# A change to a kernel

A Trainium2 kernel in Tile. Each change is traced through the code before it is run; then its result is given, and at the end why.

## The inputs

From the reference program:

~~~python
D_MODEL = 1024
BATCH = 1
SEQ = 256
DEPTH = 1
HEAD_DIM = 64
N_HEADS_DSA = 8
N_HEADS_MOBA = 8
N_IDX_HEADS = 4
IDX_DIM = 64
DSA_TOPK = 256
MOBA_BLOCK = 256
MOBA_TOPK = 3
N_BUCKETS = 32
MAX_DISTANCE = 128
D_FF = 2816
Q_BLOCK = 128
MOBA_Q_CHUNK = 32
EPS = 1e-6
W_DSA = N_HEADS_DSA * HEAD_DIM
W_MOBA = N_HEADS_MOBA * HEAD_DIM
W_IDX_Q = N_IDX_HEADS * IDX_DIM
SPLIT_SIZES = (W_DSA, W_DSA, W_DSA, W_MOBA, W_MOBA, W_MOBA, W_IDX_Q, IDX_DIM, N_IDX_HEADS, 2 * D_MODEL)
SPLIT_POINTS = tuple(int(v) for v in np.cumsum(SPLIT_SIZES)[:-1])
D_IN = int(sum(SPLIT_SIZES))
DEPTH_2 = 2
N_MIXERS = 2
N_MLA_LAYERS = (DEPTH_2 + 1) // 2
N_SB_LAYERS = DEPTH_2 // 2
BLOCK_Q = 128
MLA_HEADS = 8
MLA_Q_LORA = 384
MLA_KV_LORA = 256
MLA_NOPE = 128
MLA_ROPE = 64
MLA_V = 128
ROPE_THETA = 10000.0
POS_OFFSET_MAX = 4096
SB_HEADS = 8
SB_HEAD_DIM = D_MODEL // SB_HEADS
MEM_LEN = 256
MEM_HEADS = 4
MEM_HEAD_DIM = 128
D_FF_2 = 4 * D_MODEL
NEG_BIG = -1e30
_drawn_inputs = setup_inputs
def setup_inputs(seed=0):
    out = dict(first_inputs(seed))
    for name, value in second_inputs(seed + 1).items():
        if name != "x":
            out[name + "_2"] = value
    return out
def setup_inputs(seed=0):
    import zlib
    import numpy as np
    out = dict(_drawn_inputs(seed))
    spreads = {}
    factors = {'ffn1_norm': 3.446,
     'mix_norm': 3.247,
     'b_gate': 6.108,
     'q_norm_dsa': 8.0,
     'k_norm_dsa': 8.0,
     'q_norm_moba': 8.0,
     'k_norm_moba': 8.0,
     'ffn2_norm': 6.235,
     'rel_bias': 3.632,
     'norm_mix_2': 4.822,
     'norm_cross_2': 8.0,
     'norm_mem_2': 8.0,
     'norm_final_2': 7.877,
     'mla_g_q_2': 8.0,
     'mla_g_kv_2': 8.0,
     'norm_mlp_2': 8.0}
    for name, (base, spread) in spreads.items():
        noise = np.random.default_rng([zlib.crc32(name.encode()), seed]).standard_normal(out[name].shape)
        drawn = base * np.exp(spread * noise) if base else spread * noise
        out[name] = __import__('jax').numpy.asarray(drawn.astype(out[name].dtype))
    for name, factor in factors.items():
        out[name] = (out[name] * factor).astype(out[name].dtype)
    return out
~~~

## The kernel

This version passes the check below. Parts that the changes do not touch are left out, as marked.

~~~python
import math
from collections import deque
from contextlib import ExitStack
import numpy as np
import concourse.bass as bass
from concourse import mybir
FT = mybir.dt.float32
FR = mybir.dt.float32r
I32 = mybir.dt.int32
AF = mybir.ActivationFunctionType
OP = mybir.AluOpType
AX = mybir.AxisListType
EPS = 1e-6
BIG = -1e38
NEG = -1e30
GONE = -3e38
D = 1024
DFF = 2816
DMLP = 4096
NW = 4
PIECE = 1024
NRAW = 5
WARM = 50
class Arena:
    def __init__(self, tile, elems, slot):
        self.tile = tile
        self.SLOT = slot // 32
        self.n = elems // 32
        self.free_at = [0] * self.n
        self.used = [False] * self.n
        self.clock = 0
        self.live = 0
    def alloc(self, elems):
        n = -(-elems // 32)
        best = None
        for o in range(0, self.n - n + 1, self.SLOT if n >= self.SLOT else 4):
            if any(self.used[o:o + n]):
                continue
            s0 = o // self.SLOT * self.SLOT
            fresh = 0 if n >= self.SLOT else not any(self.used[s0:s0 + self.SLOT])
            key = (fresh, max(self.free_at[o:o + n]))
            if best is None or key < best[:2]:
                best = (*key, o)
        assert best is not None, f"arena is full: {n * 32} wanted, {self.live * 32} of {self.n * 32} live"
        o = best[2]
        for i in range(o, o + n):
            self.used[i] = True
        self.live += n
        return Buf(self, o, n, elems)
class Buf:
    def __init__(self, arena, o, n, elems):
        self.arena, self.o, self.n = arena, o, n
        self.ap = arena.tile[:, o * 32:o * 32 + elems]
    def v(self, pat=None, **kw):
        return self.ap if pat is None else self.ap.rearrange(pat, **kw)
    def free(self):
        a = self.arena
        a.clock += 1
        for i in range(self.o, self.o + self.n):
            a.used[i] = False
            a.free_at[i] = a.clock
        a.live -= self.n
class Banks:
    def __init__(self, tiles):
        self.tiles = tiles
        self.free_list = deque(range(len(tiles)))
    def alloc(self):
        assert self.free_list, "no PSUM bank"
        return Bank(self, self.free_list.popleft())
class Bank:
    def __init__(self, pool, i):
        self.pool, self.i = pool, i
        self.ap = pool.tiles[i]
    def free(self):
        self.pool.free_list.append(self.i)
class Block:
    pass
class Stream:
    def __init__(self, nc, raw, high, low, plan):
        self.nc, self.raw, self.high, self.low = nc, raw, high, low
        self.plan = plan
        self.pieces = [(b, o, src, shape) for b, (_, ps) in enumerate(plan) for (o, src, shape) in ps]
        self.loaded = 0
        self.split_piece = 0
        self.prepared = 0
        self.taken = 0
        self.free_slots = deque(range(NW))
        self.slots = {}
    def load(self, n):
        for _ in range(n):
            self._load()
    def start(self, n):
        for _ in range(n):
            self._prep()
    def _raw(self, j, shape):
        n = int(np.prod(shape))
        ap = self.raw[:, (j % NRAW) * PIECE:(j % NRAW) * PIECE + n]
        if len(shape) == 2:
            ap = ap.rearrange("p (a b) -> p a b", a=shape[0])
        return ap
    def _load(self):
        j = self.loaded
        if j < len(self.pieces):
            _, _, src, shape = self.pieces[j]
            self.nc.sync.dma_start(self._raw(j, shape), src)
            self.loaded += 1
    def _prep(self):
        b = self.prepared
        s = self.free_slots.popleft()
        self.slots[b] = s
        while self.split_piece < len(self.pieces) and self.pieces[self.split_piece][0] == b:
            j = self.split_piece
            _, o, _, shape = self.pieces[j]
            n = int(np.prod(shape))
            r = self._raw(j, (n,))
            h = self.high[:, s * 2048 + o:s * 2048 + o + n]
            lo = self.low[:, s * 2048 + o:s * 2048 + o + n]
            self.nc.scalar.activation(h, r, AF.Copy)
            self.nc.vector.tensor_sub(lo, r, h.bitcast(FT))
            self.split_piece += 1
            self._load()
        self.prepared += 1
    def next(self, key):
        assert self.plan[self.taken][0] == key, (self.plan[self.taken][0], key)
        b = self.taken
        self.taken += 1
        blk = Block()
        s = self.slots.pop(b)
        n = max(o + int(np.prod(sh)) for o, _, sh in self.plan[b][1])
        hi = self.high[:, s * 2048:s * 2048 + n]
        lo = self.low[:, s * 2048:s * 2048 + n]
        blk.h, blk.l = hi, lo
        def view(pat, **kw):
            return hi.rearrange(pat, **kw), lo.rearrange(pat, **kw)
        def done():
            self.free_slots.append(s)
            while self.free_slots and self.prepared < len(self.plan):
                self._prep()
        blk.view, blk.done = view, done
        return blk
def row_view(w, r0, nk, c0, n):
    ncol = w.shape[-1]
    return bass.AP(tensor=w.tensor, offset=w.offset + r0 * ncol + c0, ap=[[ncol, 128], [128 * ncol, nk], [1, n]])
def blk_rows(w, r0, nk, c0, n):
    step = max(1, PIECE // n)
    ps = []
    for k in range(0, nk, step):
        m = min(step, nk - k)
        ps.append((k * n, row_view(w, r0 + k * 128, m, c0, n), (m, n)))
    return ps
def col_blocks(key, w, c0, n, nk=8):
    return [(key, blk_rows(w, k * 128, min(4, nk - k), c0, n)) for k in range(0, nk, 4)]
def make_plan(a):
    plan = []
    def ffn(key, gu, down, n):
        gu, down = gu[0], down[0]
        def U(c):
            for k in (0, 4):
                plan.append((key + "u", [(0, row_view(gu, k * 128, 4, c * 256, 256), (4, 256)),
                                         (1024, row_view(gu, k * 128, 4, DFF + c * 256, 256), (4, 256))]))
        def Dn(c):
            plan.append((key + "d", blk_rows(down, c * 256, 2, 0, 1024)))
        for c in range(n):
            U(c)
            if c >= 2:
                Dn(c - 2)
        Dn(n - 2)
        Dn(n - 1)
    def mlp(key, wi, wo):
        for c in range(9):
            if c < 8:
                plan.extend(col_blocks(key + "u", wi, c * 512, 512))
            if c >= 1:
                for k in (0, 2):
                    plan.append((key + "d", blk_rows(wo, ((c - 1) * 4 + k) * 128, 2, 0, 1024)))
    def rows_out(key, w, nk):
        for k in range(0, nk, 2):
            plan.append((key, blk_rows(w, k * 128, 2, 0, 1024)))
    def cross(key, i):
        plan.extend(col_blocks(key + "q", a["xa_w_q_2"][i], 0, 512))
        if i:
            for c in (0, 256):
                plan.append((key + "k", blk_rows(a["xa_w_kv_2"][i], 0, 8, c, 256)))
        plan.extend(col_blocks(key + "v", a["xa_w_kv_2"][i], 512, 512))
        rows_out(key + "o", a["xa_w_o_2"][i], 4)
# ... lines 186 to 209 left out
    def uq_part(k, h0, nh, c0, n):
        return bass.AP(tensor=uq.tensor, offset=uq.offset + k * 128 * 1536 + h0 * 192 + c0,
                       ap=[[1536, 128], [192, nh], [1, n]])
# ... lines 213 to 230 left out
    def __init__(self, width):
        self.width = width
        self.queue = deque()
        self.active = []
    def add(self, *gens):
        self.queue.extend(gens)
# ... lines 237 to 252 left out
    def drain(self):
        while self.queue or self.active:
            self.step()
def fused_kernel(ctx, tc, a, out):
    nc = tc.nc
    PE, ACT, DVE, POOL = nc.tensor, nc.scalar, nc.vector, nc.gpsimd
    ctx.enter_context(tc.manual_schedule())
    sb = ctx.enter_context(tc.tile_pool(name="sb", bufs=1))
    psp = ctx.enter_context(tc.tile_pool(name="ps", bufs=1, space=bass.MemoryType.PSUM))
    drp = ctx.enter_context(tc.tile_pool(name="dr", bufs=1, space=bass.MemoryType.DRAM))
    raw = sb.tile([128, NRAW * PIECE], FT, name="raw")
    wh = sb.tile([128, NW * 2048], FR, name="wh")
    wl = sb.tile([128, NW * 2048], FR, name="wl")
    hres = sb.tile([128, 2, D], FT, name="hres")
    gain = sb.tile([128, D], FT, name="gain")
    FRN = 12416
    FTN = 14720
    fr_tile = sb.tile([128, FRN], FR, name="fr_tile")
    ft_tile = sb.tile([128, FTN], FT, name="ft_tile")
    fr = Arena(fr_tile, FRN, 2048)
    ft = Arena(ft_tile, FTN, 1024)
    banks = Banks([psp.tile([128, 512], FT, name=f"bank{i}") for i in range(8)])
    identf = sb.tile([128, 128], FT, name="identf")
    identr = sb.tile([128, 128], FR, name="identr")
    mhalf = sb.tile([128, 8], FT, name="mhalf")
    cmask = sb.tile([128, 256], FT, name="cmask")
    tri = sb.tile([128, 128], FT, name="tri")
    mones = sb.tile([128, 128], FT, name="mones")
    smask = sb.tile([128, 128], FR, name="smask")
    hgain = sb.tile([128, 4], FT, name="hgain")
    cq = sb.tile([128, 2, 64], FT, name="cq")
    sq = sb.tile([128, 2, 64], FT, name="sq")
    ck = sb.tile([128, 2, 64], FT, name="ck")
    sk = sb.tile([128, 2, 64], FT, name="sk")
    bvec = drp.tile([16, 512], FT, name="bvec")
    bskew = drp.tile([16, 128 * 385], FT, name="bskew")
    def bcast_row(src, n, off=0):
        return bass.AP(tensor=src.tensor, offset=src.offset + off, ap=[[0, 128], [1, n]])
    W = Stream(nc, raw, wh, wl, make_plan(a))
    nc.sync.dma_start(hres[:, 0, 0:512], a["x"][0, 0:128, 0:512])
    nc.sync.dma_start(hres[:, 0, 512:1024], a["x"][0, 0:128, 512:1024])
    nc.sync.dma_start(gain, bcast_row(a["ffn1_norm"], D))
    W.load(2)
    nc.sync.dma_start(hres[:, 1, :], a["x"][0, 128:256, :])
    W.load(NRAW - 2)
    jp = ft.alloc(128)
    POOL.iota(jp.ap.bitcast(I32), pattern=[[1, 128]], base=0, channel_multiplier=-1)
    DVE.tensor_scalar(identf, jp.ap.bitcast(I32), 0.0, None, op0=OP.is_equal)
    DVE.memset(mhalf, -0.5)
    DVE.tensor_scalar(identr, jp.ap.bitcast(I32), 0.0, None, op0=OP.is_equal)
    def small_loads():
        for i, nm in enumerate(("q_norm_dsa", "k_norm_dsa", "q_norm_moba", "k_norm_moba")):
            g = a[nm]
            for s in range(2):
                POOL.dma_start(hgain[s * 64:(s + 1) * 64, i:i + 1],
                               bass.AP(tensor=g.tensor, offset=g.offset, ap=[[1, 64], [1, 1]]))
        DVE.memset(rb.ap[0:64], NEG)
        POOL.dma_start(rb.ap[0:32], a["rel_bias"])
        POOL.dma_start(oh.ap[0:33], a["onehot"])
        POOL.dma_start(pi.ap.bitcast(I32), bass.AP(tensor=a["positions_2"].tensor, offset=a["positions_2"].offset,
                                                   ap=[[1, 128], [128, 2]]))
        POOL.dma_start(fi.ap, bcast_row(a["inv_freq"], 32))
    rb, oh, pi, fi = ft.alloc(16), ft.alloc(384), ft.alloc(2), ft.alloc(32)
    def late_consts():
        DVE.memset(cmask[:, 0:128], 0.0)
        DVE.tensor_scalar(cmask[:, 128:256], jp.ap.bitcast(I32), 0.0, BIG, op0=OP.is_gt, op1=OP.mult)
        DVE.tensor_scalar(tri, jp.ap.bitcast(I32), 0.0, -1.0, op0=OP.is_le, op1=OP.mult)
        DVE.memset(mones, -1.0)
        DVE.tensor_scalar(smask, jp.ap.bitcast(I32), 0.0, NEG, op0=OP.is_le, op1=OP.mult)
        jp.free()
        for i in (0, 2):
            POOL.tensor_scalar(hgain[:, i:i + 1], hgain[:, i:i + 1], 0.125, None, op0=OP.mult)
        p = banks.alloc()
        PE.matmul(p.ap[0:16, 0:384], rb.ap[0:33], oh.ap[0:33], start=True, stop=True)
        bs = ft.alloc(384)
        ACT.activation(bs.ap[0:16], p.ap[0:16, 0:384], AF.Copy)
        p.free()
        POOL.dma_start(bvec[:, 0:384], bs.ap[0:16])
        POOL.dma_start(bass.AP(tensor=bskew.tensor, offset=bskew.offset, ap=[[128 * 385, 16], [385, 128], [1, 383]]),
                       bass.AP(tensor=bvec.tensor, offset=bvec.offset, ap=[[512, 16], [0, 128], [1, 383]]))
        rb.free()
        oh.free()
# ... lines 335 to 341 left out
        scale = 192.0 ** -0.5
# ... lines 343 to 346 left out
        kk, rr, tr = ft.alloc(64), ft.alloc(64), ft.alloc(64)
# ... lines 348 to 365 left out
        for b in (pi, fi, pf, ang, kk, rr, tr):
            b.free()
    def load_gain(src, off=0):
        POOL.dma_start(gain, bcast_row(src, D, off))
    def mm3(o, ah, al, bh, bl, first, last):
        PE.matmul(o, ah, bh, start=first, stop=False)
        PE.matmul(o, ah, bl, start=False, stop=False)
        PE.matmul(o, al, bh, start=False, stop=last)
    class Pair:
        def __init__(self, nk):
            self.nk = nk
            self.bh, self.bl = fr.alloc(nk * 256), fr.alloc(nk * 256)
            self.h = self.bh.v("p (t k c) -> p t k c", t=2, k=nk)
            self.l = self.bl.v("p (t k c) -> p t k c", t=2, k=nk)
        def st(self, t, k):
            return self.h[:, t, k, :], self.l[:, t, k, :]
        def both(self, k):
            return self.h[:, :, k, :], self.l[:, :, k, :]
        def put(self, t, k0, nk, src):
            h, lo = self.h[:, t, k0:k0 + nk, :], self.l[:, t, k0:k0 + nk, :]
            s = src.rearrange("p (k c) -> p k c", k=nk)
            ACT.activation(h, s, AF.Copy)
            DVE.tensor_sub(lo, s, h.bitcast(FT))
        def free(self):
            self.bh.free()
            self.bl.free()
    class Norm:
        def __init__(self, t, x, dst):
            self.t, self.x, self.dst = t, x, dst
            self.ss = ft.alloc(4)
            self.xn = ft.alloc(D)
        def square(self, n):
            s = slice(n * 512, (n + 1) * 512)
            ACT.activation(self.xn.ap[:, s], self.x[:, s], AF.Square, scale=1.0 / 32,
                           accum_out=self.ss.ap[:, n:n + 1])
        def scale(self):
            s = self.ss.ap
            POOL.tensor_scalar(s[:, 2:3], s[:, 0:1], s[:, 1:2], EPS, op0=OP.add, op1=OP.add)
            POOL.tensor_tensor(s[:, 3:4], s[:, 2:3], mhalf[:, 0:1], op=OP.pow)
            for n in range(2):
                c = slice(n * 512, (n + 1) * 512)
                DVE.scalar_tensor_tensor(self.xn.ap[:, c], self.x[:, c], s[:, 3:4], gain[:, c],
                                         op0=OP.mult, op1=OP.mult)
        def tr(self):
            for n in range(2):
                p = banks.alloc()
                for j in range(4):
                    k = n * 4 + j
                    PE.transpose(p.ap[:, j * 128:(j + 1) * 128], self.xn.ap[:, k * 128:(k + 1) * 128], identf)
                self.dst.put(self.t, n * 4, 4, p.ap)
                p.free()
            self.xn.free()
            self.ss.free()
    class Boundary:
        def __init__(self, factor, next_gain, dst=None):
            self.factor, self.next_gain = factor, next_gain
            self.dst = dst
            self.norms = [None, None]
            self.release = None
        def resid(self, t, n, bank):
            s = slice(n * 512, (n + 1) * 512)
            DVE.scalar_tensor_tensor(hres[:, t, s], bank.ap, self.factor, hres[:, t, s], op0=OP.mult, op1=OP.add)
            bank.free()
        def square(self, t, n):
            if self.norms[t] is None:
                if self.dst is None:
                    self.dst = Pair(8)
                self.norms[t] = Norm(t, hres[:, t, :], self.dst)
            self.norms[t].square(n)
        def scale(self, t):
            self.norms[t].scale()
            if t == 1 and self.next_gain is not None:
                self.next_gain()
        def tr(self, t):
            self.norms[t].tr()
            if t == 1 and self.release:
                self.release()
    def final_rows(blks, lhs, t, n, bank, start, mid=None):
        m = len(blks) * 2
        for i, b in enumerate(blks):
            h, lo = b.view("p (k c) -> p k c", k=2)
            s = slice(n * 512, (n + 1) * 512)
            if mid and i == len(blks) - 1:
                mid()
            for k in range(2):
                ah, al = lhs(t, i, k)
                mm3(bank.ap, ah, al, h[:, k, s], lo[:, k, s], start and i == 0 and k == 0, i * 2 + k == m - 1)
    def finish(run, bd, release):
        for n in range(2):
            bk = run(0, n)
# ... lines 456 to 465 left out
        bd.release = release
    def chunk(key, act, n, bd=None, evac=None, nk=8, width=4, view=None, step=None, fine=False):
        pb = [banks.alloc(), banks.alloc()]
        o = [p.ap[:, 0:n] for p in pb]
        nb = nk // width
        def part(b, t, i):
            h, lo = view(b) if view else b.view("p (k c) -> p k c", k=width)
            for k in range(width):
                ah, al = act.st(t, i * width + k)
                mm3(o[t], ah, al, h[:, k], lo[:, k], i == 0 and k == 0, i == nb - 1 and k == width - 1)
                if fine and k == width // 2 - 1:
                    step()
        if bd is not None:
            bs = [W.next(key) for _ in range(nb)]
            for i, b in enumerate(bs):
                if i == nb - 1:
                    h, lo = view(b) if view else b.view("p (k c) -> p k c", k=width)
                    for k in range(width):
                        if k == (width // 2 if n == 512 else width - 1):
                            bd.tr(1)
                        ah, al = act.st(0, i * width + k)
                        mm3(o[0], ah, al, h[:, k], lo[:, k], i == 0 and k == 0, k == width - 1)
                else:
                    part(b, 0, i)
            evac(0, pb[0])
            for i, b in enumerate(bs):
                part(b, 1, i)
            evac(1, pb[1])
            for b in bs:
                b.done()
        else:
            for i in range(nb):
                b = W.next(key)
                for t in range(2):
                    part(b, t, i)
                    if i == nb - 1:
                        evac(t, pb[t])
                    if step:
                        step()
                b.done()
    def wide(act, bks, groups, blk, i, nb, width=4, step=None):
        for q, (p, half, cols) in enumerate(groups):
            for k in range(width):
                wH, wL = cols(blk, k)
                ah, al = act.both(i * width + k)
                o = p.ap[:, half * 256:(half + 1) * 256]
                PE.matmul(o, wH, ah, start=i == 0 and k == 0 and half == 0, stop=False, skip_group_check=True)
                PE.matmul(o, wH, al, start=False, stop=False, skip_group_check=True)
                PE.matmul(o, wL, ah, start=False, stop=i == nb - 1 and k == width - 1, skip_group_check=True)
            if step and q % 2:
                step()
    def hidden_parts(T, x, k0, nk):
        h = T.h[:, :, k0:k0 + nk, :].rearrange("p t k c -> p k t c")
        lo = T.l[:, :, k0:k0 + nk, :].rearrange("p t k c -> p k t c")
        v = x.ap.rearrange("p (k t c) -> p k t c", k=nk, t=2)
        ACT.activation(h, v, AF.Copy)
        DVE.tensor_sub(lo, v, h.bitcast(FT))
    def ffn(key, act, bd_in, bd_out, next_set, mid=None, beside=None, NC=11):
        acc = {}
        hT = {}
        pend = []
        def step():
            if pend:
                pend.pop(0)()
        def first():
            hid = [None, None]
            def evac(t, p):
                x = hid[t] = ft.alloc(256)
                ACT.activation(x.ap, p.ap[:, 0:256], AF.Silu)
                DVE.tensor_mul(x.ap, x.ap, p.ap[:, 256:512])
                p.free()
            def tr():
                p = banks.alloc()
                T = hT[0] = Pair(2)
                for t in range(2):
                    for k in range(2):
                        PE.transpose(p.ap[:, (t * 2 + k) * 128:(t * 2 + k + 1) * 128],
                                     hid[t].ap[:, k * 128:(k + 1) * 128], identf)
                    hid[t].free()
                ACT.activation(T.bh.ap, p.ap, AF.Copy)
                DVE.tensor_sub(T.bl.ap, p.ap, T.bh.ap.bitcast(FT))
                p.free()
            def view(b):
                return b.view("p (g k c) -> p k g c", g=2, k=4)
            chunk(key + "u", act, 512, bd=bd_in, evac=evac, view=view)
            pend.append(tr)
        def U(c):
            pg, pu = banks.alloc(), banks.alloc()
            def cols(g, j):
                s = slice(j * 128, (j + 1) * 128)
                def f(b, k):
                    h, lo = b.view("p (g k c) -> p g k c", g=2, k=4)
                    return h[:, g, k, s], lo[:, g, k, s]
                return f
            groups = [((pg, pu)[g], j, cols(g, j)) for g in range(2) for j in range(2)]
            bs = []
            for i in range(2):
                b = W.next(key + "u")
                wide(act, None, groups, b, i, 2, step=step)
                if i == 0:
                    b.done()
            x = ft.alloc(512)
            ACT.activation(x.ap, pg.ap, AF.Silu)
            DVE.tensor_mul(x.ap, x.ap, pu.ap)
            pg.free()
            pu.free()
            b.done()
            def parts():
                hT[c] = Pair(2)
                hidden_parts(hT[c], x, 0, 2)
                x.free()
            pend.append(parts)
        def down_part(c, b, t, first):
            h, lo = b.view("p (k c) -> p k c", k=2)
            for k in range(2):
                ah, al = hT[c].st(t, k)
                for n in range(2):
                    s = slice(n * 512, (n + 1) * 512)
                    mm3(acc[t, n].ap, ah, al, h[:, k, s], lo[:, k, s], first and k == 0, False)
        first()
        for t in range(2):
            for n in range(2):
                acc[t, n] = banks.alloc()
        for c in range(1, NC):
            U(c)
            if c == 4 and mid:
                mid()
            if beside and c >= 2:
                next(beside, None)
            if c >= 2:
                b = W.next(key + "d")
                down_part(c - 2, b, 0, c == 2)
                step()
                down_part(c - 2, b, 1, c == 2)
                b.done()
                hT.pop(c - 2).free()
        act.free()
        ACT.preload_act_table_set(next_set)
        bs = [W.next(key + "d"), W.next(key + "d")]
        def run(t, n, mid=None):
            final_rows(bs, lambda t, i, k: hT[NC - 2 + i].st(t, k), t, n, acc[t, n], False, mid)
            return acc[t, n]
        def release():
            for b in bs:
                b.done()
            for c in (NC - 2, NC - 1):
                hT.pop(c).free()
        finish(run, bd_out, release)
    def mlp(key, act, bd_in, bd_out):
        acc = {}
        hT = {}
        pend = []
        def step():
            if pend:
                pend.pop(0)()
        def first():
            hid = [None, None]
            def evac(t, p):
                x = hid[t] = ft.alloc(512)
                ACT.activation(x.ap, p.ap, AF.Relu)
                DVE.tensor_mul(x.ap, x.ap, x.ap)
                p.free()
            def tr(t):
                if 0 not in hT:
                    hT[0] = Pair(4)
                x = hid[t]
                p = banks.alloc()
                for k in range(4):
                    PE.transpose(p.ap[:, k * 128:(k + 1) * 128], x.ap[:, k * 128:(k + 1) * 128], identf)
                x.free()
                hT[0].put(t, 0, 4, p.ap)
                p.free()
            chunk(key + "u", act, 512, bd=bd_in, evac=evac)
            pend.extend([lambda: tr(0), lambda: tr(1)])
        def U(c):
            pb = [banks.alloc(), banks.alloc()]
            def cols(j):
                s = slice(j * 128, (j + 1) * 128)
                def f(b, k):
                    h, lo = b.view("p (k c) -> p k c", k=4)
                    return h[:, k, s], lo[:, k, s]
                return f
            groups = [(pb[j // 2], j % 2, cols(j)) for j in range(4)]
            for i in range(2):
                b = W.next(key + "u")
                wide(act, None, groups, b, i, 2, step=step)
                if i == 0:
                    b.done()
            xs = []
            for p in pb:
                x = ft.alloc(512)
                ACT.activation(x.ap, p.ap, AF.Relu)
                DVE.tensor_mul(x.ap, x.ap, x.ap)
                p.free()
                xs.append(x)
            b.done()
            def parts(j):
                if c not in hT:
                    hT[c] = Pair(4)
                hidden_parts(hT[c], xs[j], j * 2, 2)
                xs[j].free()
            pend.extend([lambda: parts(0), lambda: parts(1)])
        def down_part(c, b, i, t):
            h, lo = b.view("p (k c) -> p k c", k=2)
            for k in range(2):
                ah, al = hT[c].st(t, i * 2 + k)
                for n in range(2):
                    s = slice(n * 512, (n + 1) * 512)
                    mm3(acc[t, n].ap, ah, al, h[:, k, s], lo[:, k, s], c == 0 and i == 0 and k == 0, False)
# ... lines 675 to 688 left out
        bs = [W.next(key + "d"), W.next(key + "d")]
        def run(t, n, mid=None):
            final_rows(bs, lambda t, i, k: hT[7].st(t, i * 2 + k), t, n, acc[t, n], False, mid)
            return acc[t, n]
        def release():
            for b in bs:
                b.done()
            hT.pop(7).free()
        finish(run, bd_out, release)
    def softmax_rows(ps, add, L, nm, c0, n, col):
        DVE.tensor_tensor_reduce(out=L[:, c0:c0 + n], in0=ps[:, c0:c0 + n], in1=add, op0=OP.add, op1=OP.min,
                                 scale=-1.0, scalar=3e38, accum_out=nm[:, col:col + 1])
    def exp_rows(L, nm, c0, n, col):
        ACT.activation(L[:, c0:c0 + n], L[:, c0:c0 + n], AF.Exp, bias=nm[:, col:col + 1], scale=-1.0,
                       accum_out=nm[:, 2 + col:3 + col])
    def causal_finish(S, add0, add1, v_at, put, done_add=lambda: None):
# ... lines 705 to 720 left out
        PT = ft.alloc(384)
# ... lines 722 to 734 left out
        def __init__(self, pair, k, half=None):
            self.pair, self.k = pair, k
            self.rows = slice(0, 128) if half is None else slice(half * 64, half * 64 + 64)
        def __call__(self, o):
            h, lo = self.pair.both(self.k)
            h, lo = h[self.rows], lo[self.rows]
            s = o.ap[self.rows, 0:256].rearrange("p (t c) -> p t c", t=2)
            ACT.activation(h, s, AF.Copy)
            DVE.tensor_sub(lo, s, h.bitcast(FT))
    def mixer(act, bd_in, bd_out):
        heads, chain, norms = Side(6), Side(1), Side(4)
        def step():
            norms.step()
            heads.step()
            chain.step()
# ... lines 750 to 752 left out
        def idx_evac(t, p):
            x = idx[t] = ft.alloc(388)
            ACT.activation(x.ap[:, 0:320], p.ap[:, 0:320], AF.Copy)
            ACT.activation(x.ap[:, 320:384], p.ap[:, 256:320], AF.Copy)
            ACT.activation(x.ap[:, 384:388], p.ap[:, 320:324], AF.Copy)
            p.free()
        def indexer():
# ... lines 760 to 771 left out
            for t in range(2):
                n = 128 * (t + 1)
                acc[t] = ft.alloc(n)
                for s in range(2):
# ... lines 776 to 779 left out
                    R = ft.alloc(2 * n)
# ... lines 781 to 802 left out
            ready.add("msel")
        def qk_evac(dst, tag, col):
            def f(t, p):
                ss, y, junk = ft.alloc(16), ft.alloc(512), ft.alloc(64)
# ... lines 807 to 829 left out
            return f
        def v_evac(dst, tag):
            def f(t, p):
                ACT.activation(dst.ap[:, t * 512:(t + 1) * 512], p.ap, AF.Copy)
                p.free()
                ready.add((tag, "v", t))
            return f
        order = [("b", h) for h in range(8)] + [("a", h) for h in range(8)]
        def load_bias(i):
            if i < 16:
                w, h = order[i]
                bias[i] = ft.alloc(256)
                hb = h + (0 if w == "a" else 8)
                s = bskew[hb:hb + 1, :]
                POOL.dma_start(bias[i].ap, bass.AP(tensor=s.tensor, offset=s.offset + 127, ap=[[384, 128], [1, 256]]))
        def head(i):
# ... lines 846 to 852 left out
            S = banks.alloc()
# ... lines 854 to 857 left out
            B = bias.pop(i)
# ... lines 859 to 862 left out
        g = {}
        def gate_chunk(c, bd=None):
            w, n = c // 2, c % 2
            s = slice(n * 512, (n + 1) * 512)
            if n == 0:
                for t in range(2):
                    g[t, w] = ft.alloc(D)
            def evac(t, p):
                DVE.tensor_add(g[t, w].ap[:, s], p.ap, gain[:, s])
                p.free()
            chunk("g", act, 512, bd=bd, evac=evac, step=step)
        def sigmoid(w):
            for n in range(2):
                for t in range(2):
                    c = slice(n * 512, (n + 1) * 512)
                    ACT.activation(g[t, w].ap[:, c], g[t, w].ap[:, c], AF.Sigmoid)
        gate_chunk(2, bd=bd_in)
# ... lines 880 to 921 left out
        def mix_tr(t, n):
            p = banks.alloc()
            for j in range(4):
                c = n * 512 + j * 128
                PE.transpose(p.ap[:, j * 128:(j + 1) * 128], g[t, 0].ap[:, c:c + 128], identf)
            mT.put(t, n * 4, 4, p.ap)
            p.free()
# ... lines 929 to 942 left out
        def after():
            count[0] += 1
            if count[0] in (2, 4):
                pend.pop(0)()
# ... lines 947 to 949 left out
        pb = [banks.alloc(), banks.alloc()]
        bs = [W.next("wo"), W.next("wo")]
        def part(t, o, i, b):
            h, lo = b.view("p (k c) -> p k c", k=4)
            for k in range(4):
                ah, al = mT.st(t, i * 4 + k)
                mm3(o.ap, ah, al, h[:, k], lo[:, k], i == 0 and k == 0, i == 1 and k == 3)
# ... lines 957 to 968 left out
        bs = [W.next("wo"), W.next("wo")]
        pb = [banks.alloc(), banks.alloc()]
# ... lines 971 to 976 left out
        h, lo = bs[1].view("p (k c) -> p k c", k=4)
# ... lines 978 to 985 left out
        def release():
            bs[0].done()
            bs[1].done()
            mT.free()
        bd_out.release = release
    def rows_finish(key, oT, bd_out, step=None, nk=8):
        acc = {}
        for t in range(2):
# ... lines 994 to 1007 left out
        return acc
    def rows_last(key, oT, acc, bd_out, step=None, nk=8):
        bs = [W.next(key), W.next(key)]
        def run(t, n, mid=None):
            final_rows(bs, lambda t, i, k: oT.st(t, nk - 4 + i * 2 + k), t, n, acc[t, n], nk == 4, mid)
            return acc[t, n]
        def release():
            for b in bs:
                b.done()
            oT.free()
        finish(run, bd_out, release)
    def mla(act, bd_in, bd_out, mem):
# ... lines 1020 to 1027 left out
        def lat_norm(p, n, y, g0):
            ss = ft.alloc(4)
            ACT.activation(y.ap[:, 0:n], p.ap[:, 0:n], AF.Square, accum_out=ss.ap[:, 0:1])
            POOL.tensor_scalar(ss.ap[:, 1:2], ss.ap[:, 0:1], 1.0 / n, EPS, op0=OP.mult, op1=OP.add)
            POOL.tensor_tensor(ss.ap[:, 2:3], ss.ap[:, 1:2], mhalf[:, 0:1], op=OP.pow)
            DVE.scalar_tensor_tensor(y.ap[:, 0:n], p.ap[:, 0:n], ss.ap[:, 2:3], gq.ap[:, g0:g0 + n],
                                     op0=OP.mult, op1=OP.mult)
            ss.free()
        def evac_a(t, p):
# ... lines 1037 to 1045 left out
            p.free()
            def tr():
                q = banks.alloc()
                for j in range(3):
                    PE.transpose(q.ap[:, j * 128:(j + 1) * 128], y.ap[:, j * 128:(j + 1) * 128], identf)
                if t == 0:
                    lat["kv"] = Pair(2)
                lat["kv"].put(t, 0, 2, q.ap[:, 0:256])
                ACT.activation(kpv[:, t, :], q.ap[:, 256:384], AF.Copy)
                q.free()
                y.free()
            pend.append(tr)
        def evac_b(t, p):
            y = ft.alloc(384)
            lat_norm(p, 384, y, 0)
            p.free()
            def tr():
                q = banks.alloc()
                for j in range(3):
                    PE.transpose(q.ap[:, j * 128:(j + 1) * 128], y.ap[:, j * 128:(j + 1) * 128], identf)
                if t == 0:
                    lat["q"] = Pair(3)
                lat["q"].put(t, 0, 3, q.ap[:, 0:384])
                q.free()
                y.free()
# ... lines 1071 to 1073 left out
        def step():
            if pend:
                pend.pop(0)()
# ... lines 1077 to 1106 left out
        def head(h):
            pair, half = divmod(h, 2)
            r = slice(half * 64, half * 64 + 64)
            qp = qpT.ap[r, pair * 256:(pair + 1) * 256]
            S = banks.alloc()
            PE.matmul(S.ap[:, 0:128], qnv[:, h, 0:128], knv[:, h, 0:128], start=True, stop=False,
                      skip_group_check=True)
            PE.matmul(S.ap[:, 128:384], qnv[:, h, 128:256], knv[:, h, :], start=False, stop=False,
                      skip_group_check=True)
            PE.matmul(S.ap[:, 0:128], qp[:, 0:128], kpe.ap[r, 0:128], start=False, stop=True, skip_group_check=True)
            PE.matmul(S.ap[:, 128:384], qp[:, 128:256], kpe.ap[r, :], start=False, stop=True, skip_group_check=True)
            yield from causal_finish(S, cmask[:, 128:256], cmask, lambda s: vv[:, s, h, :], PutO(oT, h))
# ... lines 1119 to 1136 left out
        def rope_tr(t):
            p = banks.alloc()
            for j in range(4):
                PE.transpose(p.ap[:, j * 128:(j + 1) * 128], ys[t].ap[:, j * 128:(j + 1) * 128], identf)
            ACT.activation(qpT.v("p (j t c) -> p j t c", j=4, t=2)[:, :, t, :],
                           p.ap.rearrange("p (j c) -> p j c", j=4), AF.Copy)
            p.free()
            ys[t].free()
# ... lines 1145 to 1172 left out
    mem_rstd = sb.tile([128, 4], FT, name="mem_rstd")
# ... lines 1174 to 1223 left out
    def cross(key, act, bd_in, bd_out, mem):
# ... lines 1225 to 1230 left out
        def evac_q(t, p):
            y = qn[t] = ft.alloc(512)
            ACT.activation(y.ap, p.ap, AF.Copy, scale=128.0 ** -0.5)
            p.free()
        chunk(key + "q", act, 512, bd=bd_in, evac=evac_q)
        act.free()
        def q_tr():
            for t in range(2):
                p = banks.alloc()
                for h in range(4):
                    PE.transpose(p.ap[:, h * 128:(h + 1) * 128], qn[t].ap[:, h * 128:(h + 1) * 128], identf)
                ACT.activation(qv[:, :, t, :], p.ap.rearrange("p (h c) -> p h c", h=4), AF.Copy)
                p.free()
                qn[t].free()
            return
            yield
        side.add(q_tr())
        ready = [False]
        def head(h):
            S = banks.alloc()
# ... lines 1251 to 1268 left out
            PT = ft.alloc(512)
# ... lines 1270 to 1286 left out
        def evac_v(t, p):
            ACT.activation(vv[:, t, :, :], p.ap.rearrange("p (h c) -> p h c", h=4), AF.Copy)
            p.free()
# ... lines 1290 to 1297 left out
    def sb_mixer(act, bd_in, bd_out, mem):
# ... lines 1299 to 1329 left out
        for half in range(2):
            V = ft.alloc(1024)
            vv = V.v("p (t h c) -> p t h c", t=2, h=4)
            frees.append(V)
            def evac_v(t, p):
                ACT.activation(vv[:, t], p.ap.rearrange("p (h c) -> p h c", h=4), AF.Copy)
                p.free()
# ... lines 1337 to 1340 left out
            for j in range(2):
                T = {}
# ... lines 1343 to 1357 left out
                def last(T=T, left=left):
                    left[0] -= 1
                    if not left[0]:
                        T["sq"].free()
                        T["sk"].free()
# ... lines 1363 to 1368 left out
        side.add(mem_prep(1, mem))
        acc = rows_finish("so", oT, bd_out, side.step)
        side.drain()
        for b in frees:
            b.free()
        rows_last("so", oT, acc, bd_out)
    class Last(Boundary):
        def tr(self, t):
            n = self.norms[t]
            if t == 1:
                self.release()
            for c in range(2):
                s = slice(c * 512, (c + 1) * 512)
                nc.sync.dma_start(out[0, t * 128:(t + 1) * 128, s], n.xn.ap[:, s])
            n.xn.free()
            n.ss.free()
        def square(self, t, n):
            if self.norms[t] is None:
                self.norms[t] = Norm(t, hres[:, t, :], None)
            self.norms[t].square(n)
    def gains(src, i=0):
        return lambda: load_gain(src, i * D)
    b0 = Boundary(1.0, gains(a["mix_norm"]))
    warm = banks.alloc()
    for _ in range(WARM):
        PE.transpose(warm.ap[:, 0:128], identf, identf)
    warm.free()
    for t in range(2):
        for n in range(2):
            b0.square(t, n)
        b0.scale(t)
        if t == 0:
            b0.tr(0)
        W.start(1)
    b1 = Boundary(0.5, gains(a["b_gate"], 1))
    small_loads()
    ffn("f1", b0.dst, b0, b1, "sigmoid_and_others", mid=late_consts)
    b2 = Boundary(1.0, gains(a["norm_mix_2"]))
    mixer(b1.dst, b1, b2)
    b3 = Boundary(0.5, gains(a["norm_cross_2"]))
    mem = Memory()
    ffn("f2", b2.dst, b2, b3, "natural_log_exp_and_others", beside=mem_prep(0, mem))
    b4 = Boundary(1.0, gains(a["norm_mlp_2"]))
    mla(b3.dst, b3, b4, mem)
    b5 = Boundary(1.0, gains(a["norm_mix_2"], 1))
    cross("x0", b4.dst, b4, b5, mem)
    b6 = Boundary(1.0, gains(a["norm_cross_2"], 1))
    mlp("m0", b5.dst, b5, b6)
    b7 = Boundary(1.0, gains(a["norm_mlp_2"], 1))
    sb_mixer(b6.dst, b6, b7, mem)
    b8 = Boundary(1.0, gains(a["norm_final_2"]))
    cross("x1", b7.dst, b7, b8, mem)
    b9 = Last(1.0, None)
    mlp("m1", b8.dst, b8, b9)
    b9.tr(1)
_INS = ['x', 'ffn1_norm', 'ffn1_w_gu', 'ffn1_w_down', 'mix_norm', 'w_in', 'b_gate', 'q_norm_dsa', 'k_norm_dsa',
        'q_norm_moba', 'k_norm_moba', 'w_branch_dsa', 'w_branch_moba', 'w_out', 'ffn2_norm', 'ffn2_w_gu',
# ... lines 1426 to 1428 left out
def constants():
    inv = (10000.0 ** (-np.arange(0, 64, 2, dtype=np.float64) / 64)).astype(np.float32)[None, :]
    hot = np.zeros((33, 384), np.float32)
    for j in range(383):
        d = 255 - j
# ... lines 1434 to 1442 left out
def build(arrays):
    import concourse.bacc as bacc
    import concourse.tile as tile
    nc = bacc.Bacc("TRN2", target_bir_lowering=False, num_devices=1)
    a = {k[3:]: nc.dram_tensor(k, v.shape, mybir.dt.from_np(v.dtype), kind="ExternalInput").ap()
         for k, v in arrays.items()}
    out = nc.dram_tensor("out_0", (1, 256, D), FT, kind="ExternalOutput").ap()
    with tile.TileContext(nc) as tc:
        with ExitStack() as ctx:
            fused_kernel(ctx, tc, a, out)
    return nc
def kernel(**inputs):
    from concourse.bass_utils import run_bass_kernel_spmd
    arrays = {"in_" + k: np.ascontiguousarray(inputs[k]) for k in _INS}
    arrays.update({"in_" + k: v for k, v in constants().items()})
    nc = build(arrays)
    r = run_bass_kernel_spmd(nc, [arrays], core_ids=[0])
    return r.results[0]["out_0"]
~~~

## The check

Each version is built for the chip and then run in the instruction-level simulator with its race detector on. The run must end, and the outputs must be finite and agree with the reference within bounds. A version can fail by a data race, a semaphore race, a deadlock, NaN or inf, wrong values, a read of memory that it has not written, or a refusal by the build. The simulator fills memory that was never written with NaN and refuses most reads of bytes that still belong to an earlier tile. Tile gives a tile its slot at its first write; tiles of one tag take their slots in the order in which the code first writes them, while other ready work may be reordered; a deadlock over slots is found when the kernel is built.

## Change 1, to the kernel above

~~~diff
--- before.py
+++ after.py
@@ -20,7 +20,8 @@
 NW = 4
 PIECE = 1024
 NRAW = 5
-WARM = 50
+WARM = 14
+WARM2 = 14
 class Arena:
     def __init__(self, tile, elems, slot):
         self.tile = tile
@@ -89,9 +90,6 @@
     def load(self, n):
         for _ in range(n):
             self._load()
-    def start(self, n):
-        for _ in range(n):
-            self._prep()
     def _raw(self, j, shape):
         n = int(np.prod(shape))
         ap = self.raw[:, (j % NRAW) * PIECE:(j % NRAW) * PIECE + n]
@@ -104,22 +102,26 @@
             _, _, src, shape = self.pieces[j]
             self.nc.sync.dma_start(self._raw(j, shape), src)
             self.loaded += 1
+    def piece(self, engine=None):
+        j = self.split_piece
+        b, o, _, shape = self.pieces[j]
+        if b not in self.slots:
+            self.slots[b] = self.free_slots.popleft()
+        s = self.slots[b]
+        n = int(np.prod(shape))
+        r = self._raw(j, (n,))
+        h = self.high[:, s * 2048 + o:s * 2048 + o + n]
+        lo = self.low[:, s * 2048 + o:s * 2048 + o + n]
+        self.nc.scalar.activation(h, r, AF.Copy)
+        (engine or self.nc.vector).tensor_sub(lo, r, h.bitcast(FT))
+        self.split_piece += 1
+        self._load()
+        if self.split_piece == len(self.pieces) or self.pieces[self.split_piece][0] != b:
+            self.prepared += 1
     def _prep(self):
         b = self.prepared
-        s = self.free_slots.popleft()
-        self.slots[b] = s
-        while self.split_piece < len(self.pieces) and self.pieces[self.split_piece][0] == b:
-            j = self.split_piece
-            _, o, _, shape = self.pieces[j]
-            n = int(np.prod(shape))
-            r = self._raw(j, (n,))
-            h = self.high[:, s * 2048 + o:s * 2048 + o + n]
-            lo = self.low[:, s * 2048 + o:s * 2048 + o + n]
-            self.nc.scalar.activation(h, r, AF.Copy)
-            self.nc.vector.tensor_sub(lo, r, h.bitcast(FT))
-            self.split_piece += 1
-            self._load()
-        self.prepared += 1
+        while self.prepared == b:
+            self.piece()
     def next(self, key):
         assert self.plan[self.taken][0] == key, (self.plan[self.taken][0], key)
         b = self.taken
@@ -291,7 +293,9 @@
     W = Stream(nc, raw, wh, wl, make_plan(a))
     nc.sync.dma_start(hres[:, 0, 0:512], a["x"][0, 0:128, 0:512])
     nc.sync.dma_start(hres[:, 0, 512:1024], a["x"][0, 0:128, 512:1024])
-    nc.sync.dma_start(gain, bcast_row(a["ffn1_norm"], D))
+    grow = ft.alloc(D)
+    nc.sync.dma_start(grow.ap[0:1], bass.AP(tensor=a["ffn1_norm"].tensor, offset=a["ffn1_norm"].offset,
+                                            ap=[[D, 1], [1, D]]))
     W.load(2)
     nc.sync.dma_start(hres[:, 1, :], a["x"][0, 128:256, :])
     W.load(NRAW - 2)
@@ -398,13 +402,13 @@
             s = slice(n * 512, (n + 1) * 512)
             ACT.activation(self.xn.ap[:, s], self.x[:, s], AF.Square, scale=1.0 / 32,
                            accum_out=self.ss.ap[:, n:n + 1])
-        def scale(self):
+        def scale(self, gains=(gain[:, 0:512], gain[:, 512:1024])):
             s = self.ss.ap
             POOL.tensor_scalar(s[:, 2:3], s[:, 0:1], s[:, 1:2], EPS, op0=OP.add, op1=OP.add)
             POOL.tensor_tensor(s[:, 3:4], s[:, 2:3], mhalf[:, 0:1], op=OP.pow)
             for n in range(2):
                 c = slice(n * 512, (n + 1) * 512)
-                DVE.scalar_tensor_tensor(self.xn.ap[:, c], self.x[:, c], s[:, 3:4], gain[:, c],
+                DVE.scalar_tensor_tensor(self.xn.ap[:, c], self.x[:, c], s[:, 3:4], gains[n],
                                          op0=OP.mult, op1=OP.mult)
         def tr(self):
             for n in range(2):
@@ -520,7 +524,7 @@
         v = x.ap.rearrange("p (k t c) -> p k t c", k=nk, t=2)
         ACT.activation(h, v, AF.Copy)
         DVE.tensor_sub(lo, v, h.bitcast(FT))
-    def ffn(key, act, bd_in, bd_out, next_set, mid=None, beside=None, NC=11):
+    def ffn(key, act, bd_in, bd_out, next_set, mid=None, beside=None, begin=None, NC=11):
         acc = {}
         hT = {}
         pend = []
@@ -547,7 +551,10 @@
                 p.free()
             def view(b):
                 return b.view("p (g k c) -> p k g c", g=2, k=4)
-            chunk(key + "u", act, 512, bd=bd_in, evac=evac, view=view)
+            if bd_in is None:
+                opening(key + "u", act, evac)
+            else:
+                chunk(key + "u", act, 512, bd=bd_in, evac=evac, view=view)
             pend.append(tr)
         def U(c):
             pg, pu = banks.alloc(), banks.alloc()
@@ -583,6 +590,8 @@
                     s = slice(n * 512, (n + 1) * 512)
                     mm3(acc[t, n].ap, ah, al, h[:, k, s], lo[:, k, s], first and k == 0, False)
         first()
+        if begin:
+            begin()
         for t in range(2):
             for n in range(2):
                 acc[t, n] = banks.alloc()
@@ -1388,21 +1397,81 @@
             self.norms[t].square(n)
     def gains(src, i=0):
         return lambda: load_gain(src, i * D)
-    b0 = Boundary(1.0, gains(a["mix_norm"]))
-    warm = banks.alloc()
-    for _ in range(WARM):
-        PE.transpose(warm.ap[:, 0:128], identf, identf)
-    warm.free()
-    for t in range(2):
-        for n in range(2):
-            b0.square(t, n)
-        b0.scale(t)
-        if t == 0:
-            b0.tr(0)
-        W.start(1)
+    act0 = Pair(8)
+    norms = [Norm(t, hres[:, t, :], act0) for t in range(2)]
+    ones = ft.alloc(128)
+    DVE.memset(ones.ap[0:1], 1.0)
+    pg = [banks.alloc(), banks.alloc()]
+    def warm(n):
+        for _ in range(n):
+            PE.transpose(w.ap[:, 0:128], identf, identf)
+    w = banks.alloc()
+    warm(WARM)
+    for n in range(2):
+        PE.matmul(pg[n].ap, ones.ap[0:1], grow.ap[0:1, n * 512:(n + 1) * 512], start=True, stop=True)
+    warm(WARM2)
+    w.free()
+    ones.free()
+    grow.free()
+    def norm_half(t, n):
+        p = banks.alloc()
+        for j in range(4):
+            k = n * 4 + j
+            PE.transpose(p.ap[:, j * 128:(j + 1) * 128], norms[t].xn.ap[:, k * 128:(k + 1) * 128], identf)
+        act0.put(t, n * 4, 4, p.ap)
+        p.free()
+    def opening(key, act, evac):
+        gains = [p.ap for p in pg]
+        norms[0].square(0)
+        norms[0].square(1)
+        norms[0].scale(gains)
+        W.piece()
+        norm_half(0, 0)
+        W.piece(POOL)
+        norm_half(0, 1)
+        norms[1].square(0)
+        norms[1].square(1)
+        norms[1].scale(gains)
+        W.piece()
+        W.piece()
+        bs = [W.next(key), W.next(key)]
+        pb = [banks.alloc(), banks.alloc()]
+        def part(t, i, g):
+            h, lo = bs[i].view("p (g k c) -> p g k c", g=2, k=4)
+            ks = range(4)
+            o = pb[t].ap[:, g * 256:(g + 1) * 256]
+            ab = [act.st(t, i * 4 + k) for k in ks]
+            for k in ks:
+                PE.matmul(o, ab[k][0], h[:, g, k], start=i == 0 and g == 0 and k == 0, stop=False,
+                          skip_group_check=True)
+            for k in ks:
+                PE.matmul(o, ab[k][1], h[:, g, k], start=False, stop=False, skip_group_check=True)
+            for k in ks:
+                PE.matmul(o, ab[k][0], lo[:, g, k], start=False, stop=i == 1 and k == 3, skip_group_check=True)
+        for i in range(2):
+            for g in range(2):
+                part(0, i, g)
+        norm_half(1, 0)
+        norm_half(1, 1)
+        W.piece()
+        W.piece()
+        evac(0, pb[0])
+        for i in range(2):
+            for g in range(2):
+                part(1, i, g)
+            if i == 0:
+                W.piece()
+                W.piece()
+        evac(1, pb[1])
+        for n in norms:
+            n.xn.free()
+            n.ss.free()
+        for p in pg:
+            p.free()
+        for b in bs:
+            b.done()
     b1 = Boundary(0.5, gains(a["b_gate"], 1))
-    small_loads()
-    ffn("f1", b0.dst, b0, b1, "sigmoid_and_others", mid=late_consts)
+    ffn("f1", act0, None, b1, "sigmoid_and_others", mid=late_consts, begin=small_loads)
     b2 = Boundary(1.0, gains(a["norm_mix_2"]))
     mixer(b1.dst, b1, b2)
     b3 = Boundary(0.5, gains(a["norm_cross_2"]))
~~~

### Trace

1. The hunks in order.
   - `WARM` goes from 50 to 14, and `WARM2 = 14` is new.
   - `Stream.start` is removed. `_prep` becomes a loop over a new `piece(engine)`, touching `slots`, `free_slots`, `prepared`, `raw`, `wh`, `wl`.
   - The start-up DMA of `ffn1_norm` into `gain` becomes a one-row DMA into `grow.ap[0:1]`, in a new 1024-element `ft` buffer.
   - `Norm.scale` takes `gains`, with the two halves of `gain` as default.
   - `ffn` takes `begin`, and calls `opening` when `bd_in is None`.
   - The top level drops `b0`, adds `act0`, `norms`, `ones`, two banks `pg`, warm bank `w`, `norm_half` and `opening`, and passes `begin=small_loads`.

2. Weight slots: can `piece` lose or reuse a slot? Each "f1u" block has two 1024-element pieces.
   - Piece 0 finds block 0 absent and takes slot 0. Piece 1 keeps it and sets `prepared` to 1. Pieces 2 and 3 fill slot 1, giving `prepared` 2.
   - `bs = [W.next(key), W.next(key)]` comes after those four pieces and pops blocks 0 and 1.
   - Two later pairs fill slots 2 and 3 with blocks 2 and 3, so `prepared` is 4 and `free_slots` is empty.
   - `b.done()` appends slot 0, and `_prep` runs with b = 4, whose first piece takes slot 0. The second `done` does the same with slot 1 and block 5.
   - On the last block of the plan, `self.split_piece == len(self.pieces)` ends the count without indexing past the list.

   The bookkeeping is consistent.

3. Raw ring: is piece j loaded before it is split? `W.load(2)` and `W.load(NRAW - 2)` issue pieces 0 to 4. Splitting piece 0 issues piece 5 into raw slot 0, after the code that reads that slot. Pieces 4 to 7 are split after 5 to 7 have been issued. Tile orders the overlapping accesses of `raw`, so this closes.

4. `W.piece(POOL)`: is the operation legal? Its operands are `raw`, `wh` and `wl`, all SBUF, so GpSimd's ban on PSUM is not touched. It is a subtraction of elements at the same positions, and `ACT.activation(h, r, AF.Copy)` writes `h` first. Tile makes the cross-engine wait.

5. The broadcast of `ffn1_norm`: is anything read unwritten? `ones.ap[0:1]` gets 1.0 by memset and `grow.ap[0:1]` gets 1024 floats by DMA. The matmul contracts over one partition, [1,128] against [1,512], and fills a whole [128,512] bank with `start=True`. Each output is 1.0 times a gain. Both operands are FT, as in the existing `rb`/`oh` matmul. `ones.free()` and `grow.free()` only release arena space; a later reuse is an overlapping access within `ft_tile` that Tile orders. This closes.

6. `scale(gains)` with PSUM: the inputs are `self.x` in SBUF, scalar `s[:, 3:4]` in SBUF, and `gains[n]` in PSUM. The Trainium skill's page "PSUM — Partial Sum Buffer" allows VectorE at most one tensor input from PSUM, and there is exactly one here. The operand shapes are [128,512] on both sides.

7. Bank count: `pg` holds 2, and `w` makes 3 until it is freed. In `opening`, `pg` plus `pb` is 4, and `norm_half` makes 5 of 8. `evac` frees `pb`, and the loop at the end frees `pg`. Then `acc` takes 4, U takes 2 and the pending `tr` takes 1, which is 7. No assertion follows.

8. Accumulation in `part`: does one start per bank serve both halves? Only `i == 0 and g == 0 and k == 0` starts. It clears the bits over the whole 2 KiB bank, so the first g = 1 matmul on columns 256 to 511 finds clear bits and overwrites. Later ones add. This is the rule on the same skill page. Each i, g runs 4 high·high, 4 low·high and 4 high·low products, the set that `mm3` makes. `evac` reads gate columns 0:256 and up columns 256:512, matching g = 0 and 1.

9. Activation order: `norm_half(0, 0)` and `(0, 1)` fill all 8 k of t = 0 before `part(0, ...)`. The two for t = 1 precede `part(1, ...)`. Both `Norm` objects own separate `xn` and `ss`, freed after use. `small_loads` now runs after `first()`, still ahead of `late_consts` at c = 4, which uses `rb`, `oh` and `hgain`. Nothing is left unwritten here.

10. Arena `ft`: the live buffers at the opening are grow 1024, jp 128, rb/oh/pi/fi, two xn of 1024, two ss and ones 128, near 5000 of 14720. `act0` takes 4096 of 12416 in `fr`. There is room.

11. Who writes `gain` now? Before the change there were two early writes.
   - The first was `nc.sync.dma_start(gain, bcast_row(a["ffn1_norm"], D))`, now removed.
   - The second came from `b0 = Boundary(1.0, gains(a["mix_norm"]))`: on `b0.scale(1)`, `self.next_gain()` ran `load_gain(mix_norm)`, a DMA into `gain`.

   The diff deletes `b0` and all its calls. Does a new line load `mix_norm`? `opening` calls `norms[1].scale(gains)` on `Norm`, which has no `next_gain`. `begin` is `small_loads`, whose printed lines write `hgain`, `rb`, `oh`, `pi`, `fi` and not `gain`. No added line names `mix_norm`.

12. Who reads `gain` next? `b1 = Boundary(0.5, gains(a["b_gate"], 1))` is the output boundary of "f1". `Boundary.scale(t)` calls `self.norms[t].scale()` with no argument, so the default `gain[:, 0:512]` and `gain[:, 512:1024]` are the multipliers. The load of `b_gate` follows only after t = 1: `if t == 1 and self.next_gain is not None`. So both t = 0 and t = 1 multiply by `gain` before any printed write to it.

13. Could a hidden line fill it? `finish` and `late_consts` are partly left out, and their unseen lines are not touched by the diff. The printed chain loads the following gain from the preceding boundary, as b3 loads `norm_cross_2` for b4, so `mix_norm` was b0's duty. The tile `gain` is its own buffer, so no earlier arena data sits under that name. Its 4 KiB per partition is unwritten at b1's DVE read.

14. Weighing: the weight stream, banks, accumulation and PSUM broadcast hold. The lost `mix_norm` load is certain on every schedule. It is met at the end of the first feed-forward, as a DVE read of never-written `gain`. A refusal by the build is less likely. The forecast is an uninitialised read.

Verdict before the run: it reads memory that it has not written, or goes out of bounds (chance of passing: 4 in 100).

### Result

The version read memory that it had not written, or went out of bounds.

~~~text
RuntimeError: Attempt to read data for sbuf tensor gain_69 (id: 10) accessed memory that's uninitialized
~~~

## Trying a fix

Steps 11 to 13 found this fault. The tensor `gain_69` of the message is the tile `gain`, read by the default `gains` of `Norm.scale` at `b1`. A repair has to load `mix_norm` into `gain` before that read; `opening`, right after `norms[1].scale(gains)`, is where `b0.scale(1)` did it.

~~~diff
--- before.py
+++ after.py
@@ -1433,4 +1433,5 @@
         norms[1].square(1)
         norms[1].scale(gains)
+        load_gain(a["mix_norm"])
         W.piece()
         W.piece()
~~~

The DMA fills all 128 rows and 1024 columns of `gain` before `b1` multiplies by it, and the `b_gate` load still follows at t = 1. Inside `opening` the name `gains` is a local list, so `load_gain` is called directly. No bank or arena space is added. What remains is a second fault hidden by the first, perhaps in the GpSimd subtraction, in the matmul order or in left-out lines; that risk is modest. Chance of passing: 87 in 100.

The patched version passed the check.

The run confirms that `gain` is filled before its first read and the check found no second fault; the patched version was not run on a chip. The patch cures the fault: it restores a lost load and adds no wait beyond that load's own. It keeps all of the change and gives nothing up. A call of `load_gain(a["mix_norm"])` at the top level, just before `ffn("f1", ...)`, would also mend it.

## Why change 1 failed

The deciding rule is that memory must be written before it is read; it comes from the check. Before the change, `self.next_gain()` in `Boundary.scale` protected these lines: called by `b0.scale(1)`, it loaded `mix_norm`, the gain that `b1` reads.

On a chip (not run) the multiply would use leftover SBUF contents in place of `mix_norm`, so the result would be wrong there too.

The trace in hindsight. Steps 11 and 12 decided it. Step 10 is false in its total: "near 5000 of 14720". The buffers it lists are grow 1024, jp 128, rb 32, oh 384, pi 32, fi 32, two xn 2048, two ss 64 and ones 128 after rounding to 32 elements: 3872. It also counts grow and ones as live at the opening, although `grow.free()` and `ones.free()` run before `ffn` calls `opening`. The space still suffices. Step 13 rested on left-out lines of `finish` and `late_consts`; the message shows that none of them filled `gain` in time. The patched version keeps the slot, bank and broadcast code of steps 2 to 9 and passed with it.

To carry over. When a change deletes an object that runs a callback, such as `b0` with its `next_gain`, list every write that the callback made and find who makes it now, before the first later read of that buffer.
